# A change to a kernel

A Trainium2 kernel in raw Bass. Each change is traced through the code before it is run; then its result is given, and at the end why.

## The inputs

From the reference program:

~~~python
D_MODEL = 1024
BATCH = 1
SEQ = 128
DEPTH = 1
DEC_BATCH = 1
DEC_SEQ = 512
PAST_LEN = 128
GRID_W = 64
N_DIFF_HEADS = 4
DIFF_HEAD_DIM = 64
ATT_WIDTH = N_DIFF_HEADS * 2 * DIFF_HEAD_DIM
N_FOURIER_GROUPS = 4
FOURIER_GROUP_DIM = 128
FOURIER_WIDTH = N_FOURIER_GROUPS * FOURIER_GROUP_DIM
MIX_WIDTH = ATT_WIDTH + FOURIER_WIDTH
IN_WIDTH = 3 * ATT_WIDTH + FOURIER_WIDTH
ROPE_BASE = 10000.0
Q_BLOCK = 128
N_PEER_HEADS = 8
PEER_KEY_DIM = 256
N_KEYS = 128
N_EXPERTS = N_KEYS * N_KEYS
PEER_TOPK = 16
TOKEN_BLOCK = 128
EPS = 1e-6
kernel_name = "hybrid_diffattn_fnet_peer_dit_step"
_drawn_inputs = setup_inputs
def setup_inputs(seed: int = 0) -> dict:
    key = jax.random.key(seed)
    ks = jax.random.split(key, 24)
    f32 = jnp.float32
    nrm = lambda k, shp, sc: jax.random.normal(k, shp, f32) * sc
    D = D_MODEL
    cshape = (DEC_BATCH, DEPTH, PAST_LEN, N_DIFF_HEADS, 2 * DIFF_HEAD_DIM)
    return {
        "x_prompt": nrm(ks[0], (BATCH, SEQ, D), 1.0),
        "x_sample": nrm(ks[1], (DEC_BATCH, DEC_SEQ, D), 1.0),
        "cache_k": nrm(ks[2], cshape, 1.0),
        "cache_v": nrm(ks[3], cshape, 1.0),
        "c": nrm(ks[4], (DEC_BATCH, D), 1.0),
        "c_ctx": nrm(ks[5], (D,), 1.0),
        "w_mod": nrm(ks[6], (DEPTH, D, 6 * D), D ** -0.5),
        "b_mod": nrm(ks[7], (DEPTH, 6 * D), 0.01),
        "norm1_g": 1.0 + nrm(ks[8], (DEPTH, D), 0.05),
        "w_in": nrm(ks[9], (DEPTH, D, IN_WIDTH), D ** -0.5),
        "lam_q1": nrm(ks[10], (DEPTH, DIFF_HEAD_DIM), 0.1),
        "lam_k1": nrm(ks[11], (DEPTH, DIFF_HEAD_DIM), 0.1),
        "lam_q2": nrm(ks[12], (DEPTH, DIFF_HEAD_DIM), 0.1),
        "lam_k2": nrm(ks[13], (DEPTH, DIFF_HEAD_DIM), 0.1),
        "subln_g": 1.0 + nrm(ks[14], (DEPTH, 2 * DIFF_HEAD_DIM), 0.05),
        "w_fourier": nrm(ks[15], (DEPTH, N_FOURIER_GROUPS, FOURIER_GROUP_DIM, FOURIER_GROUP_DIM), FOURIER_GROUP_DIM ** -0.5),
        "w_out": nrm(ks[16], (DEPTH, MIX_WIDTH, D), MIX_WIDTH ** -0.5),
        "norm2_g": 1.0 + nrm(ks[17], (DEPTH, D), 0.05),
        "w_query": nrm(ks[18], (DEPTH, D, N_PEER_HEADS * PEER_KEY_DIM), D ** -0.5),
        "sub_keys": nrm(ks[19], (DEPTH, N_PEER_HEADS, 2, N_KEYS, PEER_KEY_DIM // 2), (PEER_KEY_DIM // 2) ** -0.5),
        "expert_u": nrm(ks[20], (DEPTH, N_EXPERTS, D), D ** -0.5),
        "expert_v": nrm(ks[21], (DEPTH, N_EXPERTS, D), 0.5),
        "final_g": 1.0 + nrm(ks[22], (D,), 0.05),
    }
def setup_inputs(seed=0):
    import zlib
    import numpy as np
    out = dict(_drawn_inputs(seed))
    spreads = {}
    factors = {'lam_q1': 5.712}
    for name, (base, spread) in spreads.items():
        noise = np.random.default_rng([zlib.crc32(name.encode()), seed]).standard_normal(out[name].shape)
        drawn = base * np.exp(spread * noise) if base else spread * noise
        out[name] = __import__('jax').numpy.asarray(drawn.astype(out[name].dtype))
    for name, factor in factors.items():
        out[name] = (out[name] * factor).astype(out[name].dtype)
    return out
~~~

## The kernel

This version passes the check below. Parts that the changes do not touch are left out, as marked.

~~~python
import math
from contextlib import ExitStack
import numpy as np
import concourse.bass as bass
from concourse import mybir
ds = bass.ds
P = 128
D = 1024
KD = D // P
NBLK = 5
NSMP = 4
H = 4
DH = 64
NC = 512
HC = NC // 2
# ... lines 16 to 20 left out
PH = 8
TOPK = 16
NCAND = 80
NKEY = 128
SLOTS = PH * TOPK
LAM_INIT = 0.8 - 0.6 * math.exp(-0.3 * 0)
EPS = 1e-6
NEG = -3.0e38
WRING = 3
NB1 = NKEY
NDEN = 3
# ... lines 32 to 37 stand in the diff
ORDER = (1, 2, 3, 4, 0)
FIN = (4, 0, 1, 2, 3)
QUAD = 4
QUADS = P // QUAD
HALFQ = QUADS // 2
HT2 = NBLK * P // 2
QJOBS = PH * 4
GROUPS = PH * NBLK // 2
SPAN = 32
SPANQ = SPAN // QUAD
GCUT = (0, 8, PAIRS)
TWICE = PAIRS // 2
# ... lines 50 to 54 left out
def chunk_order():
# ... lines 56 to 59 left out
    return {name: i for i, name in enumerate(order)}
# ... lines 61 to 105 left out
def program(nc, xall, condT, w_mod, b_mod, norm1_g, w_in, lam4, subln_g, w_fourier, w_out, norm2_g,
# ... lines 107 to 112 left out
    with ctx:
        def sb(name, shape, dt=f32):
            return ctx.enter_context(nc.sbuf_tensor(name, shape, dt))
        def sem(name):
            return ctx.enter_context(nc.semaphore(name))
        ident = sb("ident", [P, P])
# ... lines 119 to 129 left out
        idx = sb("idx", [P, 2, SLOTS], u32)
        idxn = sb("idxn", [P, 2, RR], u32)
        gates = sb("gates", [P, 2, SLOTS])
        dots = sb("dots", [P, 2, SLOTS])
        sel = sb("sel", [P, 2, SLOTS])
        gsum = sb("gsum", [P, 2, PH])
        rhs_more = sb("rhs_more", [P, QUAD, NKEY])
        XO, G2O, MO, BO, WO, CO = 0, 5120, 7168, 13312, 18432, 35840
        ARENA = 51200
        with ExitStack() as over:
            def laid(name, shape, dt):
                return over.enter_context(nc.sbuf_tensor(name, shape, dt))
# ... lines 142 to 162 left out
        def cutout(lo, n, rows=slice(0, P)):
            return arena[rows, lo:lo + n] if lo < WO else arena_w[rows, lo - WO:lo - WO + n]
        X = cutout(XO, 5120).rearrange("p (b d) -> p b d", b=NBLK)
        fstage = cutout(XO + 2560, 2048).rearrange("p (r m n) -> p r m n", r=2, m=2)
        Wt = cutout(XO, 1280).rearrange("p (r n) -> p r n", r=2)
        probs = cutout(XO + 1280, 2560).rearrange("p (r m n) -> p r m n", r=2, m=2)
        junk = cutout(BO, D)
        chunk = cutout(WO, WRING * KD * NC).rearrange("p (r k n) -> p r k n", r=WRING, k=KD)
        H1 = X
        H2 = [cutout(BO, D)] + [cutout(WO + (MOD_CH + IN_CH) % WRING * KD * NC + b * D, D) for b in range(NSMP - 1)]
        H2.append(cutout(CO + 14336, D))
        mixT = cutout(WO + WRING * KD * NC, 5120).rearrange("p (k t) -> p k t", k=KD)
        G2 = cutout(G2O, 2048).rearrange("p (c d) -> p c d", c=2)
        M = cutout(MO, 6144).rearrange("p (c w d) -> p c w d", c=2, w=3)
        SC2, SH2, G1 = range(3)
        qT2 = cutout(MO, 4 * NBLK * P).rearrange("p (i j t) -> p i j t", i=2, j=2)
        keys = cutout(MO + 4 * NBLK * P, 2048).rearrange("p (g n) -> p g n", g=16)
        wq_in = [cutout(CO + 10240, KD * NC).rearrange("p (k n) -> p k n", k=KD)] + [chunk[:, r] for r in (0, 2, 1)]
        wq_hi = [wq_hi_even, wq_hi_odd] * 2
        wq_lo = [wq_lo_first[:, :, :]] + [w_lo[:, r] for r in (0, 2, 1)]
        gbuf = cutout(WO, NKEY * P).rearrange("p (c i t) -> p c i t", c=2, t=HB)
        lhs1 = [cutout(lo + w * 512, 512).rearrange("p (t n) -> p t n", t=QUAD)
# ... lines 185 to 191 stand in the diff
        pos = cutout(XO + 2560, 640).bitcast(u32).rearrange("p (b h j) -> p b h j", b=NBLK, h=PH)
        cand = cutout(XO + 3200, 2 * NCAND).rearrange("p (h n) -> p h n", h=2)
        cand2 = cutout(XO + 3360, 2 * NCAND).rearrange("p (h n) -> p h n", h=2)
        rest = cutout(XO + 3520, 512).rearrange("p (i j n) -> p i j n", i=2, j=2)
        idxf = cutout(XO + 3520, 128).bitcast(bf16).rearrange("p (w j h) -> p w j h", h=PH, w=2)
        ranks = cutout(XO + 3648, 128).bitcast(bf16).rearrange("p (w n) -> p w n", w=2)
        far, rowf, colf, lowf = [cutout(XO + lo, 64).bitcast(bf16) for lo in (3776, 3840, 3904, 3968)]
        posb = cutout(XO + 4032, 128).bitcast(u32).rearrange("p (h j) -> p h j", h=PH)
# ... lines 200 to 206 stand in the diff
        n2high = cutout(WO + 16384 + 5 * P, P // 2).bitcast(bf16)
        def by_rank(t):
            return t.rearrange("p h j -> p j h")
        def spread(t):
            return t.rearrange("p (j h) -> p j h", h=PH)
        accS = cutout(XO, 2 * D).rearrange("p (s d) -> p s d", s=2)
        h2row = (H2[4], H2[0])
        V_in = cutout(BO + 1024, 2 * D).rearrange("p (j d) -> p j d", j=2)
        rows_under = sb("rows_under", [P, 6, D])
        late = sb("late", [P, (NBLK + 1) * D])
# ... lines 217 to 223 left out
        V_hi, V_lo = [[t[:, :, lo:lo + P] for lo in (0, P + TD)] for t in (hT_hi, hT_lo)]
        rowr = [rows_under[:, r, :] for r in range(6)] + [cutout(BO + 3072 + r * D, D) for r in range(2)]
# ... lines 226 to 252 left out
        gates_d = nc.dram_tensor("gates_scratch", (PAIRS, P, 2 * NDEN, 2, HB), f32, kind="Internal").ap()
        ps = ctx.enter_context(nc.psum_tensor("ps", [P, 8, NC], f32))
        s_x = sem("s_x"); s_cond = sem("s_cond"); s_const = sem("s_const"); s_bmod = sem("s_bmod")
        s_gbc = sem("s_gbc"); s_kc = sem("s_kc"); s_vc = sem("s_vc"); s_rope = sem("s_rope")
        s_dft = sem("s_dft"); s_wq = [sem(f"s_wq{i}") for i in range(4)]; s_keys = sem("s_keys"); s_fing = sem("s_fing")
        s_chunk = [sem(f"s_chunk{i}") for i in range(WRING)]
        s_chunk_used = sem("s_chunk_used")
        s_xr = [sem(f"s_xr{b}") for b in range(NBLK)]
        s_out = sem("s_out")
        s_set = sem("s_set"); s_exps = sem("s_exps"); s_sil = sem("s_sil")
        s_lamsum = sem("s_lamsum"); s_lamexp = sem("s_lamexp"); s_lam = sem("s_lam")
        s_fill1 = sem("s_fill1"); s_hthi = sem("s_hthi"); s_whi = sem("s_whi"); s_wlo = sem("s_wlo"); s_wused = sem("s_wused"); s_act1 = sem("s_act1"); s_dve1 = sem("s_dve1")
        s_rows = sem("s_rows"); s_bc = sem("s_bc")
        s_sq1 = sem("s_sq1"); s_var1 = sem("s_var1"); s_rstd1 = sem("s_rstd1"); s_h1 = sem("s_h1"); s_mod2 = sem("s_mod2")
        s_dftr = sem("s_dftr"); s_fly = sem("s_fly")
        s_scores = sem("s_scores"); s_amax = sem("s_amax"); s_exp = sem("s_exp"); s_w = sem("s_w")
        s_wT = sem("s_wT"); s_wTc = sem("s_wTc"); s_pv = sem("s_pv"); s_praw = sem("s_praw"); s_asq = sem("s_asq"); s_avar = sem("s_avar")
        s_arstd = sem("s_arstd"); s_att = sem("s_att"); s_attT = sem("s_attT"); s_mix = sem("s_mix")
        s_fill2 = sem("s_fill2"); s_h2hi = sem("s_h2hi"); s_dve2 = sem("s_dve2")
        s_qhi = sem("s_qhi"); s_qlo = sem("s_qlo"); s_qlop = sem("s_qlop"); s_qfill = sem("s_qfill"); s_qev = sem("s_qev"); s_score = sem("s_score"); s_taken = sem("s_taken")
        s_x1 = sem("s_x1"); s_sq2 = sem("s_sq2"); s_var2 = sem("s_var2"); s_rstd2 = sem("s_rstd2"); s_h2 = sem("s_h2")
# ... lines 274 to 280 stand in the diff
        s_vin = [sem(f"s_vin{i}") for i in range(2)]
        s_gin = [sem(f"s_gin{i}") for i in range(2)]
        s_uhi = sem("s_uhi"); s_ulo = sem("s_ulo"); s_vhi = sem("s_vhi"); s_vlo = sem("s_vlo")
        s_a = sem("s_a"); s_ge = sem("s_ge"); s_c = sem("s_c"); s_chi = sem("s_chi"); s_clo = sem("s_clo")
        s_v = sem("s_v")
        s_row = [sem(f"s_row{i}") for i in range(RR)]
        s_used = sem("s_used"); s_gelu = sem("s_gelu"); s_coef = sem("s_coef")
        s_x2 = sem("s_x2"); s_sq3 = sem("s_sq3"); s_var3 = sem("s_var3"); s_rstd3 = sem("s_rstd3"); s_y = sem("s_y")
        s_step = sem("s_step"); s_setp = sem("s_setp")
        CHUNK = chunk_order()
        DFT_C = MOD_CH + IN_CH
# ... lines 292 to 308 left out
        def _(sp):
            for i in range(CHUNKS):
# ... lines 311 to 314 left out
                if i < DFT_C:
                    kind, at = list(CHUNK)[i]
                    c = at if kind == "mod" else [IN_COL[x] for x in ("k", "q", "v", "f")][at]
                    src = (w_mod_v if kind == "mod" else w_in_v)[:, :, c * NC:(c + 1) * NC]
                elif i == DFT_C:
                    src = dft_seq_d[:, :, 0, :]
                else:
                    c = i - OUT_C
                    src = w_out_v[:, :, c * NC:(c + 1) * NC]
                sp.dma_start(dftS if i == DFT_C else chunk[:, i % WRING], src).then_inc(s_chunk[i % WRING], 16)
# ... lines 325 to 357 left out
            sp.wait_ge(s_score, PH * NBLK)
# ... lines 359 to 361 left out
            for b in range(1, NDEN + 1):
                for half in range(2):
                    sp.wait_ge(s_gev, QUADS * (b - 1) + QUADS // 2 * (half + 1))
# ... lines 365 to 398 left out
            at = [GCUT[1] // 2] + [2 * NBLK + 3 * b for b in range(NBLK + 1)] + [TWICE]
            for b in range(NBLK + 1):
# ... lines 401 to 403 left out
                else:
                    sp.dma_start(fing, final_g.unsqueeze(0).broadcast_to([P, D])).then_inc(s_fing, 16)
# ... lines 406 to 411 left out
        def _(pool):
# ... lines 413 to 439 left out
            def stage_rows(k, i, g, count):
                at = (2 * i + g) * RR
                src = idx[:, k, at:at + RR] if isinstance(i, int) else idx[:, k, ds(at, RR)]
                pool.tensor_copy(idxn[:, g, :], src).then_inc(s_ix, 1)
                pool.wait_ge(s_ix, 2 * i + g + count + 1)
                pool.sem_inc(s_staged, 1)
            def fetch(table, i, g, count, row, first):
                if first and row == 0:
                    pool.wait_ge(s_gout[0], 16 * NDEN)
# ... lines 449 to 451 left out
                if first and row == 6:
                    pool.wait_ge(s_gq, QUADS * NDEN)
# ... lines 454 to 467 left out
            def gate_rows(b, p):
                q = (b - 1) * QUADS + p
                if p == AIDED:
                    pool.wait_ge(s_selT, b)
                if q >= RR1:
                    pool.wait_ge(s_gq, q - RR1 + 1)
                for t in range(QUAD):
                    at = p * QUAD + t
                    ins = pool.tensor_scalar(rhs1[AIDED][:, t, :], iota[:, :], selT[:, b % 2, 0, at:at + 1],
                                             selT[:, b % 2, 1, at:at + 1], ALU.is_equal, ALU.mult)
                ins.then_inc(s_rhs1p, 1)
            pool.wait_ge(s_mix, NBLK)
            pool.tensor_scalar(slope, iota[:, :], -2.0, None, ALU.mult).then_inc(s_tab, 1)
            pool.tensor_tensor(n2, iota[:, :], iota[:, :], ALU.mult).then_inc(s_tab, 1)
            pool.wait_ge(s_tab, 2)
            pool.tensor_copy(n2high, n2).then_inc(s_tab, 1)
            pool.wait_ge(s_tab, 3)
            pool.tensor_tensor(n2low, n2, n2high, ALU.subtract).then_inc(s_tab, 1)
            pool.tensor_scalar(n2top, n2high, ident[:, 96:97], None, ALU.mult).then_inc(s_tab, 1)
            pool.wait_ge(s_tab, 5)
            pool.tensor_scalar(n2low, n2low, ident[:, 97:98], None, ALU.mult).then_inc(s_tab, 1)
            pool.wait_ge(s_tab, 6)
            pool.tensor_tensor(n2rows, n2top, n2low, ALU.add).then_inc(s_tab, 1)
            pool.wait_ge(s_tab, 7)
# ... lines 492 to 497 left out
            for ci in (2, 3):
# ... lines 499 to 503 left out
                if ci == 2:
                    pool.tensor_tensor(curve[0:32], token_of(0), by_key(slope[0:32]), ALU.mult).then_inc(s_curve, 1)
                    pool.wait_ge(s_curve, 1)
            for i, lo in enumerate((32, 64)):
                pool.tensor_copy(curve[lo:lo + SPAN], token_of(lo)).then_inc(s_curve, 1)
                pool.wait_ge(s_curve, 2 + i)
            pool.tensor_copy(curve[96:128], by_key(n2rows[96:128])).then_inc(s_curve, 1)
            pool.wait_ge(s_curve, 4)
            pool.wait_ge(s_qfill, 24)
            pool.memset(stack[96:128], 1.0).then_inc(s_curve, 1)
            pool.wait_ge(s_curve, 5)
# ... lines 515 to 517 left out
            pool.wait_ge(s_idx, 1)
# ... lines 519 to 524 left out
            pool.memset(cutout(XO, 2 * D), 0.0).then_inc(s_acc0, 1)
            with pool.Fori(1, SLOTS // 16) as i:
                sixteen(expert_u, 0, i, 0)
            pool.wait_ge(s_idx, 2)
# ... lines 529 to 535 left out
        def _(act):
            act.dma_start(cond[:, :, :], condT).then_inc(s_cond, 16)
            act.dma_start(bmod, b_mod).then_inc(s_bmod, 16)
            act.dma_start(ident[:, :], ident_d).then_inc(s_const, 16)
            act.dma_start(lamv[:, :, :], lam4.unsqueeze(0).broadcast_to([P, 4, DH])).then_inc(s_const, 16)
            act.dma_start(gsub[:, :], subln_g.unsqueeze(1)).then_inc(s_const, 16)
            act.dma_start(gbc[:, 0, :], norm1_g.unsqueeze(0).broadcast_to([P, D])).then_inc(s_gbc, 16)
            act.dma_start(gbc[:, 1, :], norm2_g.unsqueeze(0).broadcast_to([P, D])).then_inc(s_gbc, 16)
# ... lines 544 to 550 left out
            for b in range(NBLK):
                if b:
                    act.wait_ge(s_sq1, b)
                act.activation(junk, X[:, b], ACT.Square, accum_out=ss[:, b:b + 1]).then_inc(s_sq1, 1)
# ... lines 555 to 560 left out
            def mod_out(j):
                src = bank1("mod", j)
                if j >= 2:
                    act.wait_ge(s_bc, 4 * (j - 1))
                act.copy(rows[:, j % 2, :], src[:, 0:HC]).then_inc(s_rows, 1)
# ... lines 566 to 573 left out
            def weights_high(ci):
                i = CHUNK["in", ci]
                act.wait_ge(s_chunk[i % WRING], 16 * (i // WRING + 1))
                for k in range(KD):
# ... lines 578 to 581 left out
                    act.copy(w_hi[ci][:, k, :], chunk[:, i % WRING, k, :]).then_inc(s_whi, 1)
            def rows_high(b):
                for half in range(2):
                    src = bank1("hT", b, half).rearrange("p (k t) -> p k t", k=4)
                    act.copy(HT_hi[:, 4 * half:4 * half + 4, b * P:(b + 1) * P], src).then_inc(s_hthi, 1)
# ... lines 587 to 596 left out
            for ci, c in enumerate(("k", "q")):
                if ci:
                    between(1)
                for b in range(NBLK):
                    if b == 0:
# ... lines 602 to 604 left out
                        act.copy(heads[:, 0, :], bank1("z", c, 0)).then_inc(s_act1, 1)
# ... lines 606 to 608 left out
                    else:
                        dst = kT if c == "k" else qT
                        at = (b - 1) * P if c == "q" or b == 1 else b * P
# ... lines 612 to 620 left out
            for b in range(NBLK):
# ... lines 622 to 624 left out
                act.copy(V[:, vb, :], bank1("z", "v", b)).then_inc(s_act1, 1)
# ... lines 626 to 630 left out
            for b in range(NBLK):
                act.copy(F[:, b, :], bank1("z", "f", b)).then_inc(s_act1, 1)
            act.copy(fold[:, 0], bank1("fold", 0).rearrange("p (g n) -> p g n", g=4)).then_inc(s_act1, 1)
            units = [(s, g) for s in range(2) for g in range(4)]
            def mix_out(u):
                s, g = u
                src = bank1("fmix", s, g)
                if s == 0:
                    act.copy(mixT[:, 4 + g, 0:P], src[:, 0:P]).then_inc(s_act1, 1)
                else:
                    act.copy(mixT[:, 4 + g, P:NBLK * P].rearrange("p (q r) -> p r q", r=4),
                             src.rearrange("p (r q) -> p r q", r=4)).then_inc(s_act1, 1)
            for i, u in enumerate(units):
                src = bank1("fa", *u)
                if u[0]:
                    act.copy(by_rest(i, 0), src.rearrange("p (r m q) -> p r m q", r=2, m=2)).then_inc(s_act1, 1)
                else:
                    act.copy(fstage[:, i % 2, 0, 0:P], src[:, 0:P]).then_inc(s_act1, 1)
# ... lines 649 to 664 left out
            def weights_out(i):
# ... lines 666 to 669 left out
                if b == 0:
                    act.copy(WtT[:, i % 2, 0, :], ps[:, 4, 0:P]).then_inc(s_wTc, 1)
                else:
                    act.copy(WtT[:, i % 2, 0:4, :], ps[:, 4, :].rearrange("p (s n) -> p s n", s=4))
                    act.copy(WtT[:, i % 2, 4, :], ps[:, 5, 0:P]).then_inc(s_wTc, 1)
            def values_out(b):
# ... lines 676 to 678 left out
                act.copy(att[b % 2], ps[:, 6, :]).then_inc(s_praw, 1)
# ... lines 680 to 707 left out
            def square2(b):
                act.wait_ge(s_x1, 2 * (b + 1))
                act.activation(H2[b], X[:, b], ACT.Square, accum_out=ss[:, b:b + 1]).then_inc(s_sq2, 1)
            def query_high(ci, ks):
                act.wait_ge(s_wq[ci], 16)
                for k in ks:
                    act.copy(wq_hi[ci][:, k, :], wq_in[ci][:, k, :]).then_inc(s_qhi, 1)
            def turned_high(b):
                for half in range(2):
                    i = B2.pos["h2T", b, half]
                    act.wait_ge(s_fill2, i + 1)
                    act.copy(hT_hi[:, 4 * half:4 * half + 4, b * P:(b + 1) * P],
                             ps[:, i % 8, :].rearrange("p (k t) -> p k t", k=4)).then_inc(s_h2hi, 1)
# ... lines 721 to 732 left out
            for m in range(QJOBS):
                h, z_, w = m // 4, m // 2 % 2, m % 2
                act.wait_ge(s_qfill, m + 1)
                if h >= 2:
                    act.wait_ge(s_score, NBLK * (h - 1))
                act.copy(qT2[:, h % 2, w, z_ * HT2:(z_ + 1) * HT2], ps[:, 4 + m % 4, 0:HT2]).then_inc(s_qev, 1)
                if m % 8 < 4 and m < 24:
                    query_high(m // 8 + 1, range(m % 8 * 2, m % 8 * 2 + 2))
            def one_hot(q):
                act.wait_ge(s_diff, q + 1)
                if q >= LR:
# ... lines 744 to 749 stand in the diff
            def sel_out(b):
                act.wait_ge(s_selfill, b)
                act.copy(selT[:, b % 2], ps[:, 0, 0:2 * P].rearrange("p (w t) -> p w t", w=2)).then_inc(s_selT, 1)
            def share_exps(n):
                act.wait_ge(s_top, n + 1)
                act.activation(top[:, n], top[:, n], ACT.Exp).then_inc(s_gexp, 1)
            def split_u(n, r, k):
                act.wait_ge(s_uin[r], 16 * k)
                act.copy(U_hi[:, r], U_in[:, r]).then_inc(s_uhi, 1)
            def split_v(n, r, k, first):
                act.wait_ge(s_vin[r], 16 * k)
                if not first:
# ... lines 762 to 767 stand in the diff
                one_hot(q)
            for q in range(NDEN * QUADS):
                b, p = q // QUADS + 1, q % QUADS
                if b >= 2 and p in (0, HALFQ):
                    act.wait_ge(s_gout[p // HALFQ], 16 * (b - 1))
                act.wait_ge(s_gq, q + 1)
                at = p % HALFQ * QUAD
                act.copy(gbuf[:, p // HALFQ, :, at:at + QUAD],
                         ps[:, 2 + q % 4, :].rearrange("p (t n) -> p n t", t=QUAD)).then_inc(s_gev, 1)
                if q + LR - 1 < NDEN * QUADS:
# ... lines 778 to 784 stand in the diff
                if b == NDEN and p == 12:
                    share_exps(b)
                if b == NDEN and p in (10, 14):
                    split_u(p // 14, p // 14, 1)
                if b == NDEN and p == 18:
                    split_v(0, 0, 1, True)
            share_exps(NDEN + 1)
            def experts(i, first, last):
                for j in range(2):
                    n = i * 2 + j
                    act.wait_ge(s_a, n + 1)
                    if not first:
                        act.wait_ge(s_clo, n - 1)
                    act.activation(act_t[:, j], ps[:, j, 0:TD], ACT.Gelu).then_inc(s_ge, 1)
# ... lines 799 to 801 left out
                    act.copy(C_hi[:, j], act_t[:, j]).then_inc(s_chi, 1)
                    if not (last and j):
                        split_v(n + 1, 1 - j, i + 1 + j, first and j == 0)
# ... lines 805 to 807 left out
            act.wait_ge(s_gout[0], 16 * NDEN)
            act.wait_ge(s_gout[1], 16 * (NDEN - 1))
# ... lines 810 to 827 left out
            for n, b in enumerate(FIN):
                act.wait_ge(s_x2, n + 1)
                dst = accS[:, SPARSE.index(b)] if b in SPARSE else tmp2[b - 1]
                act.activation(dst, XF[:, b], ACT.Square, accum_out=ss[:, b:b + 1]).then_inc(s_sq3, 1)
        @block.vector
        def _(dve):
            steps = [0]
            def link(ins):
                steps[0] += 1
                ins.then_inc(s_step, 1)
                dve.wait_ge(s_step, steps[0])
            def note1(ins):
                steps[0] += 1
                ins.then_inc(s_step, 1)
# ... lines 842 to 849 left out
            dve.tensor_tensor(sil[:, :, :, 0], cond[:, :, :], sig, ALU.mult).then_inc(s_sil, 1)
            dve.wait_ge(s_const, 48)
            link(dve.tensor_tensor(lamv[:, 0:2, :], lamv[:, 0:2, :], lamv[:, 2:4, :], ALU.mult))
            dve.tensor_reduce(lam[:, 0:2], lamv[:, 0:2, :], AX.X, ALU.add).then_inc(s_lamsum, 1)
# ... lines 854 to 856 left out
            dve.tensor_scalar(lam[:, 7:8], gsub[:, :], 1.0 - LAM_INIT, None, ALU.mult).then_inc(s_lam, 1)
            dve.wait_ge(s_sq1, NBLK)
            dve.tensor_scalar(ss[:, :], ss[:, :], 1.0 / D, EPS, ALU.mult, ALU.add).then_inc(s_var1, 1)
# ... lines 860 to 865 left out
            def normalised(b):
# ... lines 867 to 869 left out
                dve.tensor_tensor(H1[:, b], H1[:, b], M1[:, c, 1, :], ALU.add).then_inc(s_h1, 1)
# ... lines 871 to 874 left out
            def rope(c, b):
# ... lines 876 to 890 left out
                for w in range(2):
                    sw = sin[:, :, w, :].unsqueeze(1).broadcast_to([P, 8, 2, 16])
                    ins = dve.tensor_tensor(t1[:, :, :, w, :], zu[:, :, :, 1 - w, :], sw, ALU.mult)
                steps[0] += 1
                ins.then_inc(s_step, 1)
                dve.wait_ge(s_step, steps[0])
                dve.tensor_tensor(out, ropet[:, 0, :], ropet[:, 1, :], ALU.add).then_inc(s_dve1, 1)
# ... lines 898 to 903 left out
            def rows_low(b):
                for half in range(2):
                    dve.wait_ge(s_hthi, 2 * b + half + 1)
                    at = (slice(None), slice(4 * half, 4 * half + 4), slice(b * P, (b + 1) * P))
                    dve.tensor_tensor(HT_lo[at], ps[:, B1.pos[("hT", b, half)] % 8, :].rearrange("p (k t) -> p k t", k=4),
                                      HT_hi[at].bitcast(f32), ALU.subtract).then_inc(s_dve1, 1)
# ... lines 910 to 945 left out
            half = note1(dve.tensor_tensor(F[:, 3], F[:, 1], F[:, 3], ALU.subtract))
            blocks_in(4)
            dve.tensor_tensor(pairs13, F[:, 2], F[:, 4], ALU.add)
            half = note1(dve.tensor_tensor(F[:, 4], F[:, 2], F[:, 4], ALU.subtract))
            dve.wait_ge(s_step, half)
# ... lines 951 to 954 left out
            for i, u in enumerate(units):
                src = bank1("fb", *u)
                if i >= 2:
                    dve.wait_ge(s_fill1, B1.pos[("fmix",) + units[i - 2]] + 1)
                if u[0]:
                    dve.tensor_copy(by_rest(i, 1), src.rearrange("p (r m q) -> p r m q", r=2, m=2)).then_inc(s_dve1, 1)
                else:
                    dve.tensor_copy(fstage[:, i % 2, 1, 0:P], src[:, 0:P]).then_inc(s_dve1, 1)
# ... lines 963 to 976 left out
            def combine(i):
# ... lines 978 to 982 left out
                dve.scalar_tensor_tensor(out=Wt[:, i % 2, 0:n_], in0=probs[:, i % 2, 1, 0:n_], scalar=asum[:, i % 2, 1:2],
                                         in1=Wt[:, i % 2, 0:n_], op0=ALU.mult, op1=ALU.add).then_inc(s_w, 1)
            def att_var(b):
                dve.wait_ge(s_asq, H * (b + 1))
                dve.tensor_scalar(ss4[:, 0, :], ss4[:, 0, :], 1.0 / P, EPS, ALU.mult, ALU.add).then_inc(s_avar, 1)
            def att_norm(b):
                dve.wait_ge(s_arstd, b + 1)
                a = att[b % 2].rearrange("p (h e) -> p h e", h=H)
                dve.tensor_tensor(a, a, ss4[:, 1, :].unsqueeze(2).broadcast_to([P, H, P]), ALU.mult).then_inc(s_att, 1)
# ... lines 992 to 1007 left out
            def make_h2(b):
                c = min(b, 1)
                dve.wait_ge(s_sq2, b + 1)
                dve.tensor_scalar(ss[:, b:b + 1], ss[:, b:b + 1], 1.0 / D, EPS, ALU.mult, ALU.add).then_inc(s_var2, 1)
# ... lines 1012 to 1014 left out
                dve.tensor_tensor(H2[b], H2[b], M[:, c, SH2, :], ALU.add).then_inc(s_h2, 1)
            def merge(b, half):
# ... lines 1017 to 1020 left out
                src = bank2("merge", b, half)
                dve.tensor_tensor(H2[b][:, cols], src, M[:, c, G1, cols], ALU.mult).then_inc(s_dve2, 1)
                dve.wait_ge(s_dve2, B2.emptied(B2.pos[("merge", b, half)])[1])
                dve.tensor_tensor(X[:, b, cols], X[:, b, cols], H2[b][:, cols], ALU.add).then_inc(s_x1, 1)
            def turned_low(b):
                for half in range(2):
                    dve.wait_ge(s_h2hi, 2 * b + half + 1)
                    at = (slice(None), slice(4 * half, 4 * half + 4), slice(b * P, (b + 1) * P))
                    dve.tensor_tensor(hT_lo[at], bank2("h2T", b, half).rearrange("p (k t) -> p k t", k=4),
                                      hT_hi[at].bitcast(f32), ALU.subtract).then_inc(s_dve2, 1)
# ... lines 1031 to 1058 left out
            def note(ins):
                steps[0] += 1
                ins.then_inc(s_step, 1)
                return steps[0]
            quads = [0]
            def gate_quads(b, count):
                for _ in range(count if b else 0):
                    gate_rows(b, quads[0] % QUADS)
                    quads[0] += 2 if quads[0] % RR1 == AIDED - 1 else 1
# ... lines 1068 to 1076 left out
            def pair_first(n, g):
                for hh in range(2):
                    dve.wait_ge(s_step, made[hh])
                    made[hh] = note(dve.max(top[:, n, 2 * g + hh, 0:8], cand[:, hh, :]))
            def pair_rest(n, g):
                for hh in range(2):
                    dve.wait_ge(s_step, made[hh])
# ... lines 1084 to 1086 left out
            def pair_second(n, g):
                for hh in range(2):
                    dve.wait_ge(s_step, made[hh])
                    made[hh] = note(dve.max(top[:, n, 2 * g + hh, 8:16], cand2[:, hh, :]))
            def pair_last(n, g):
                for hh in range(2):
                    dve.wait_ge(s_step, made[hh])
                    made[hh] = note(dve.max_index(pos[:, n, 2 * g + hh, 8:16], top[:, n, 2 * g + hh, 8:16], cand2[:, hh, :]))
            def key_tops(i, paired):
                chains = [(c, w) for c in (2 * i, 2 * i + 1) for w in range(2)]
                def at(c, w):
# ... lines 1098 to 1108 left out
                for k, (c, w) in enumerate(chains):
                    values, _, others, bank = at(c, w)
                    dve.wait_ge(s_step, done[k])
# ... lines 1112 to 1119 left out
                for k, (c, w) in enumerate(chains):
                    values, _, others, _ = at(c, w)
                    dve.wait_ge(s_step, done[k])
                    done[k] = note(dve.max(values[:, 8:16], others))
                if paired:
                    pair_rest(*paired)
                for k, (c, w) in enumerate(chains):
                    values, places_, others, _ = at(c, w)
                    dve.wait_ge(s_step, done[k])
                    done[k] = note(dve.max_index(places_[:, 8:16], values[:, 8:16], others))
# ... lines 1130 to 1132 left out
            def select(n, bd=0, share=(0, 0, 0, 0)):
                b = ORDER[n]
                link(dve.tensor_copy(gsum[:, 1, :], top[:, n, :, 0]))
                dve.tensor_tensor(top[:, n], top[:, n],
                                  gsum[:, 1, :].unsqueeze(2).broadcast_to([P, PH, TOPK]),
                                  ALU.subtract).then_inc(s_top, 1)
                link(dve.tensor_copy(idxf, besti[:, n].rearrange("p h w j -> p w j h")))
                dve.tensor_scalar(posb[:, :, :], pos[:, n], 3, None, ALU.logical_shift_right)
                link(dve.tensor_scalar(pos[:, n], pos[:, n], 7, None, ALU.bitwise_and))
                link(dve.scalar_tensor_tensor(out=spread(far), in0=by_rank(posb[:, :, :]), scalar=9.0, in1=by_rank(pos[:, n]),
                                              op0=ALU.is_equal, op1=ALU.mult))
                dve.tensor_scalar(spread(rowf), by_rank(posb[:, :, :]), -1.0, 0.0, ALU.add, ALU.max)
                dve.tensor_scalar(spread(colf), by_rank(posb[:, :, :]), 1.0, 8.0, ALU.is_equal, ALU.mult)
# ... lines 1146 to 1179 stand in the diff
                    dve.wait_ge(s_selT, b)
                q = (b - 1) * QUADS + p
                if q >= RR1:
                    dve.wait_ge(s_gq, q - RR1 + 1)
                for t in range(QUAD):
                    at = p * QUAD + t
                    ins = dve.tensor_scalar(rhs1[q % RR1][:, t, :], iota[:, :], selT[:, b % 2, 0, at:at + 1],
                                            selT[:, b % 2, 1, at:at + 1], ALU.is_equal, ALU.mult)
                ins.then_inc(s_rhs1, 1)
            def choose(n, bd, pairs_share, select_share, weights_share):
                pair_sums(n, 3)
                gate_quads(bd, pairs_share)
                pair_first(n, 3)
                gate_quads(bd, pairs_share)
                pair_rest(n, 3)
                pair_second(n, 3)
                pair_last(n, 3)
                dve.wait_ge(s_step, made[1])
# ... lines 1198 to 1205 stand in the diff
                dve.wait_ge(s_vhi, n + 1)
                dve.tensor_tensor(V_lo[r], V_in[:, r].rearrange("p (k n) -> p k n", k=KD), V_hi[r].bitcast(f32),
                                  ALU.subtract).then_inc(s_vlo, 1)
            dve.wait_ge(s_out, 32)
            dve.wait_ge(s_spill, 16 * NBLK)
            dve.tensor_copy(identb, ident[:, :])
            query_low(1, range(KD))
            for i in range(GROUPS):
                key_tops(i, (i % NBLK, i // NBLK - 1) if i >= NBLK else None)
            choose(0, 0, 0, 0, (0, 0))
            choose(1, 1, 2, 3, (2, 6))
# ... lines 1217 to 1221 left out
            gate_quads(3, 6)
            choose(4, 0, 0, 0, (0, 0))
            def experts(turn, g, last, row):
# ... lines 1225 to 1227 left out
                for j in range(2):
# ... lines 1229 to 1231 left out
                    dve.tensor_tensor(sums, sums, weights[:, j], ALU.mult).then_inc(s_c, 1)
# ... lines 1233 to 1242 left out
            def dot_row(k):
                def go(i, q):
                    dve.wait_ge(s_row[q], 16 * (i + 1))
                    at = (i - 16 * k) * 8 + q
                    dst = dots[:, k, at:at + 1] if isinstance(at, int) else dots[:, k, ds(at, 1)]
                    dve.scalar_tensor_tensor(out=rowr[q], in0=rowr[q], scalar=1.0, in1=h2row[k],
                                             op0=ALU.mult, op1=ALU.mult, accum_out=dst).then_inc(s_used, 1)
                return go
            def add_row(k):
                def go(i, q):
                    dve.wait_ge(s_row[q], 16 * (i + 1))
                    dve.wait_ge(s_used, i * 8 + q)
                    at = (i - 32 - 16 * k) * 8 + q
                    c = dots[:, k, at:at + 1] if isinstance(at, int) else dots[:, k, ds(at, 1)]
                    dve.scalar_tensor_tensor(out=accS[:, k], in0=rowr[q], scalar=c, in1=accS[:, k],
                                             op0=ALU.mult, op1=ALU.add).then_inc(s_used, 1)
                return go
            def coefs(k):
                dve.wait_ge(s_gelu, k + 1)
                dve.tensor_tensor(dots[:, k, :], dots[:, k, :], gates[:, 1 - k, :], ALU.mult).then_inc(s_coef, 1)
                dve.wait_ge(s_coef, k + 1)
            def residual(n):
# ... lines 1265 to 1277 left out
                dve.tensor_tensor(XF[:, b], XF[:, b], a, ALU.add).then_inc(s_x2, 1)
            def norm3(n):
# ... lines 1280 to 1283 left out
                dve.tensor_scalar(ss[:, b:b + 1], ss[:, b:b + 1], 1.0 / D, EPS, ALU.mult, ALU.add).then_inc(s_var3, 1)
                dve.wait_ge(s_rstd3, n + 1)
                dve.scalar_tensor_tensor(out=XF[:, b], in0=XF[:, b], scalar=rstd[:, b:b + 1], in1=fing,
                                         op0=ALU.mult, op1=ALU.mult).then_inc(s_y, 1)
# ... lines 1288 to 1310 left out
        def _(pe):
# ... lines 1312 to 1322 left out
            def modulation(j):
# ... lines 1324 to 1334 left out
                for q in range(4):
                    at = q // 2 * HC
# ... lines 1337 to 1547 left out
            def query(m):
# ... lines 1549 to 1555 left out
                for k in range(KD):
# ... lines 1557 to 1560 left out
                    last = products3(ps[:, 4 + m % 4, 0:HT2], wq_hi[ci][:, k, cols], wq_lo[ci][:, k, cols],
# ... lines 1562 to 1567 left out
                    elif k == KD - 1:
                        last.then_inc(s_qfill, 1)
            for m in range(QJOBS):
                query(m)
                if m == 1:
                    turned(4)
            for n in range(NBLK):
                score((PH - 1) * NBLK + n)
            def stack_fill(b):
                pe.wait_ge(s_key2, b)
                if b > 1:
                    pe.wait_ge(s_stack, b - 1)
                for g in range(4):
                    for c in range(3):
# ... lines 1582 to 1594 stand in the diff
                    pe.wait_ge(s_stack, b)
                if q >= 2:
                    pe.wait_ge(s_lhs1, q - 1)
                nc.tensor.matmul(ps[:, 6 + q % 2, :], stack[:, b % 2, p // SPANQ, :],
                                 curve[:, p % SPANQ].rearrange("p t n -> p (t n)"), start=True, stop=True).then_inc(s_diff, 1)
            def dense_gates(q):
                pe.wait_ge(s_lhs1, q + 1)
                if q % RR1 == AIDED:
                    pe.wait_ge(s_rhs1p, q // RR1 + 1)
                else:
                    pe.wait_ge(s_rhs1, q // RR1 * AIDED + q % RR1 + 1)
                if q >= 4:
                    pe.wait_ge(s_gev, q - 3)
                for t in range(QUAD):
                    last = nc.tensor.matmul(ps[:, 2 + q % 4, t * P:(t + 1) * P], lhs1[q % LR][:, t, :],
                                            rhs1[q % RR1][:, t, :], start=True, stop=True)
                last.then_inc(s_gq, 1)
# ... lines 1612 to 1617 stand in the diff
                differences(q)
            for q in range(NDEN * QUADS):
# ... lines 1620 to 1626 stand in the diff
            def scores_u(n, j, first):
                pe.wait_ge(s_ulo, n + 1)
                if not first:
                    pe.wait_ge(s_ge, n - 1)
                for k in range(KD):
                    last = products3(ps[:, j, 0:TD], U_hi[:, j, k, :], U_lo[:, j, k, :],
                                     hT_hi[:, k, P:P + TD], hT_lo[:, k, P:P + TD], k == 0, k == KD - 1)
                last.then_inc(s_a, 1)
            def sums_v(n, j, start, stop):
                pe.wait_ge(s_clo, n + 1)
                pe.wait_ge(s_vlo, n + 1)
                for b in range(NDEN):
                    tok = slice(b * P, (b + 1) * P)
                    for half in range(2):
                        col = slice(half * 4, (half + 1) * 4)
                        last = products3(ps[:, 2 + 2 * b + half, :], C_hi[:, j, tok], C_lo[:, j, tok],
                                         V_hi[j][:, col, :], V_lo[j][:, col, :], start, stop)
                last.then_inc(s_v, 1)
            def experts(i, first, last):
# ... lines 1646 to 1651 left out
            pe.wait_ge(s_gev, QUADS * NDEN)
# ... lines 1653 to 1659 left out
def _constants():
    ident = np.eye(P, dtype=np.float32)
# ... lines 1662 to 1678 left out
def kernel(**inputs):
# ... lines 1680 to 1682 left out
    ident, cos, sin, seq, ch = _constants()
# ... lines 1684 to 1707 left out
~~~

## The check

Each version is built for the chip and then run in the instruction-level simulator with its race detector on. The run must end, and the outputs must be finite and agree with the reference within bounds. A version can fail by a data race, a semaphore race, a deadlock, NaN or inf, wrong values, a read of memory that it has not written, or a refusal by the build. The simulator fills memory that was never written with NaN and refuses most reads of bytes that still belong to an earlier tile.

## Change 1, to the kernel above

~~~diff
--- before.py
+++ after.py
@@ -32,6 +32,7 @@
 TD = NDEN * P
 PAIRS = NB1 // 2
 SPARSE = (4, 0)
+LATE_PICK = 4
 RPB = 4
 RR = 8
 SEG = NB1 // 4
@@ -185,7 +186,7 @@
                 for lo in (WO + 16384, CO + 12288) for w in range(2)]
         rhs1 = [cutout(CO + 13312 + w * 512, 512).rearrange("p (t n) -> p t n", t=QUAD) for w in range(2)] + [rhs_more[:, :, :],
                 cutout(BO + 3072, 512).rearrange("p (t n) -> p t n", t=QUAD)]
-        onehot = cutout(BO + 4096, 1024).bitcast(bf16).rearrange("p (j s) -> p j s", j=TOPK)
+        onehots = [cutout(lo, 1024).bitcast(bf16).rearrange("p (j s) -> p j s", j=TOPK) for lo in (BO + 4096, MO + 3072)]
         besti = cutout(XO, 1280).bitcast(u32).rearrange("p (b h w j) -> p b h w j", b=NBLK, h=PH, w=2)
         best = cutout(XO + 1280, 640).rearrange("p (r b h w j) -> p r b h w j", r=2, b=NBLK, h=2, w=2)
         top = cutout(XO + 1920, 640).rearrange("p (b h j) -> p b h j", b=NBLK, h=PH)
@@ -200,7 +201,7 @@
         selT = cutout(XO + 4160, 512).rearrange("p (i j t) -> p i j t", i=2, j=2)
         key2 = cutout(XO + 4672, 192).bitcast(bf16).rearrange("p (c n) -> p c n", c=3)
         identb = cutout(XO + 4864, 64).bitcast(bf16)
-        square = cutout(BO + 4096, P)
+        square = cutout(XO + 4928, P)
         stack = cutout(BO + 3584, 512).bitcast(bf16).rearrange("p (b g n) -> p b g n", b=2, g=4)
         curve = cutout(CO + 10240, 2048).bitcast(bf16).rearrange("p (q t n) -> p q t n", q=SPANQ, t=QUAD)
         slope, n2, n2low, n2rows, n2top = [cutout(WO + 16384 + i * P, P) for i in range(5)]
@@ -274,7 +275,7 @@
         s_top = sem("s_top"); s_gexp = sem("s_gexp"); s_idx = sem("s_idx"); s_gate = sem("s_gate")
         s_staged = sem("s_staged"); s_ix = sem("s_ix")
         s_spill = sem("s_spill"); s_xf = sem("s_xf")
-        s_selT = sem("s_selT"); s_selfill = sem("s_selfill"); s_diff = sem("s_diff"); s_key2 = sem("s_key2"); s_stackfill = sem("s_stackfill"); s_stack = sem("s_stack"); s_curve = sem("s_curve"); s_tab = sem("s_tab"); s_lhs1 = sem("s_lhs1"); s_rhs1 = sem("s_rhs1"); s_rhs1p = sem("s_rhs1p")
+        s_selT = sem("s_selT"); s_selfill = sem("s_selfill"); s_diff = sem("s_diff"); s_key2 = sem("s_key2"); s_eqs = sem("s_eqs"); s_picked = sem("s_picked"); s_keysq = sem("s_keysq"); s_keysq0 = sem("s_keysq0"); s_stackfill = sem("s_stackfill"); s_stack = sem("s_stack"); s_curve = sem("s_curve"); s_tab = sem("s_tab"); s_lhs1 = sem("s_lhs1"); s_rhs1 = sem("s_rhs1"); s_rhs1p = sem("s_rhs1p")
         s_gq = sem("s_gq"); s_gev = sem("s_gev"); s_gout = [sem(f"s_gout{i}") for i in range(2)]
         s_gpart = [sem(f"s_gpart{i}") for i in range(len(GCUT) - 1)]; s_acc0 = sem("s_acc0")
         s_uin = [sem(f"s_uin{i}") for i in range(2)]
@@ -744,6 +745,15 @@
                     act.wait_ge(s_gq, q - LR + 1)
                 act.activation(lhs1[q % LR], ps[:, 6 + q % 2, :].rearrange("p (t n) -> p t n", t=QUAD),
                                ACT.Relu, bias=1.0, scale=-1.0).then_inc(s_lhs1, 1)
+            def key_squares(n):
+                act.wait_ge(s_picked, 2 * n + 2)
+                if n:
+                    act.wait_ge(s_stackfill, n)
+                    act.wait_ge(s_key2, n)
+                act.copy(key2[:, 0, :], ps[:, 0, 256:384]).then_inc(s_keysq0, 1)
+                act.activation(square, ps[:, 0, 256:384], ACT.Square).then_inc(s_keysq0, 1)
+                act.wait_ge(s_keysq0, 2 * n + 2)
+                act.copy(key2[:, 1, :], square).then_inc(s_keysq, 1)
             def stack_out(b):
                 act.wait_ge(s_stackfill, b)
                 act.copy(stack[0:96, b % 2], ps[0:96, 1, :].rearrange("p (g n) -> p g n", g=4)).then_inc(s_stack, 1)
@@ -762,6 +772,7 @@
                     act.wait_ge(s_v, n - 1)
                 act.copy(V_hi[r], V_in[:, r].rearrange("p (k n) -> p k n", k=KD)).then_inc(s_vhi, 1)
             share_exps(0)
+            key_squares(0)
             stack_out(1)
             sel_out(1)
             for q in range(LR - 1):
@@ -778,7 +789,9 @@
                     one_hot(q + LR - 1)
                 if b < NDEN and p == 12:
                     share_exps(b)
-                if b < NDEN and p == 25:
+                if b < NDEN and p == 23:
+                    key_squares(b)
+                if b < NDEN and p == 27:
                     stack_out(b + 1)
                 if b < NDEN and p == 28:
                     sel_out(b + 1)
@@ -1146,34 +1159,48 @@
                 link(dve.tensor_tensor(spread(lowf), by_rank(pos[:, n]), spread(far), ALU.subtract))
                 dve.tensor_tensor(ranks[:, 0, :], rowf, far, ALU.add)
                 link(dve.tensor_tensor(ranks[:, 1, :], colf, lowf, ALU.add))
-                if n:
-                    dve.wait_ge(s_selfill, min(n, NDEN))
                 for w in range(2):
                     gate_quads(bd, share[2 * w])
+                    onehot = onehots[w if n < LATE_PICK else 0]
                     o4 = onehot.rearrange("p j (s h) -> p j s h", h=PH)
+                    if n and n < LATE_PICK:
+                        dve.wait_ge(s_picked, 2 * n - 1 + w)
+                    elif w == 0:
+                        dve.wait_ge(s_picked, 2 * LATE_PICK)
                     link(dve.tensor_tensor(o4, spread(ranks[:, w, :]).unsqueeze(1).broadcast_to([P, TOPK, TOPK, PH]),
                                            places[:, :, :].unsqueeze(2).broadcast_to([P, TOPK, TOPK, PH]), ALU.is_equal))
-                    eqs = note(dve.tensor_tensor(o4, o4, idxf[:, w].unsqueeze(2).broadcast_to([P, TOPK, TOPK, PH]), ALU.mult))
-                    gate_quads(bd, share[2 * w + 1])
-                    dve.wait_ge(s_step, eqs)
+                    eqs = dve.tensor_tensor(o4, o4, idxf[:, w].unsqueeze(2).broadcast_to([P, TOPK, TOPK, PH]), ALU.mult)
+                    if n < LATE_PICK:
+                        eqs.then_inc(s_eqs, 1)
+                        gate_quads(bd, share[2 * w + 1])
+                        continue
+                    link(eqs)
                     for n_ in (8, 4, 2):
                         link(dve.tensor_tensor(onehot[:, 0:n_], onehot[:, 0:n_], onehot[:, n_:2 * n_], ALU.add))
                     link(dve.tensor_tensor(sel[:, w, :].rearrange("p (h s) -> p s h", h=PH), spread(onehot[:, 0]),
                                            spread(onehot[:, 1]), ALU.add))
+                if ORDER[n] in SPARSE and n >= LATE_PICK:
+                    choice_rows(n, sel[:, 0, :], sel[:, 1, :])
+            def choice_rows(n, first, second):
+                dve.scalar_tensor_tensor(out=idx[:, SPARSE.index(ORDER[n]), :], in0=first, scalar=float(NKEY), in1=second,
+                                         op0=ALU.mult, op1=ALU.add).then_inc(s_idx, 1)
+            def finish(n):
                 if n < NDEN:
-                    dve.tensor_copy(key2[:, 0, :], sel[:, 1, :])
-                    link(dve.tensor_tensor(square, sel[:, 1, :], sel[:, 1, :], ALU.mult))
-                    link(dve.tensor_copy(key2[:, 1, :], square))
+                    dve.wait_ge(s_keysq, n + 1)
                     dve.tensor_tensor(key2[:, 2, :], square, key2[:, 1, :], ALU.subtract).then_inc(s_key2, 1)
-                if b in SPARSE:
-                    dve.scalar_tensor_tensor(out=idx[:, SPARSE.index(b), :], in0=sel[:, 0, :], scalar=float(NKEY), in1=sel[:, 1, :],
-                                             op0=ALU.mult, op1=ALU.add).then_inc(s_idx, 1)
+                elif n < LATE_PICK:
+                    dve.wait_ge(s_picked, 2 * n + 2)
+                    dve.tensor_copy(sel[:, 1, :].rearrange("p (h j) -> p h j", h=PH), spread(ps[:, 0, 256:384]).rearrange("p j h -> p h j"))
+                    dve.wait_ge(s_step, note(dve.tensor_copy(sel[:, 0, :].rearrange("p (h j) -> p h j", h=PH),
+                                                             spread(ps[:, 0, 384:512]).rearrange("p j h -> p h j"))))
+                    choice_rows(n, sel[:, 0, :], sel[:, 1, :])
             def gate_weights(n):
                 b = ORDER[n]
                 dve.wait_ge(s_gexp, n + 1)
                 link(dve.tensor_reduce(gsum[:, 0, :], top[:, n], AX.X, ALU.add))
                 link(dve.reciprocal(gsum[:, 0, :], gsum[:, 0, :]))
-                dve.tensor_tensor(gates[:, min(b, 1), :].rearrange("p (h j) -> p h j", h=PH), top[:, n],
+                dve.tensor_tensor((spread(gates[:, 1, :]).rearrange("p j h -> p h j") if n < NDEN else
+                                   gates[:, min(b, 1), :].rearrange("p (h j) -> p h j", h=PH)), top[:, n],
                                   gsum[:, 0, :].unsqueeze(2).broadcast_to([P, PH, TOPK]), ALU.mult).then_inc(s_gate, 1)
             def gate_rows(b, p):
                 if p == 0:
@@ -1198,8 +1225,11 @@
                 select(n, bd, (select_share,) * 4)
                 gate_quads(bd, weights_share[0])
                 gate_weights(n)
+                finish(n)
                 gate_quads(bd, weights_share[1])
             def split_u(n, r):
+                if isinstance(n, int) and n == 1:
+                    dve.wait_ge(s_picked, 2 * LATE_PICK)
                 dve.wait_ge(s_uhi, n + 1)
                 dve.tensor_tensor(U_lo[:, r], U_in[:, r], U_hi[:, r].bitcast(f32), ALU.subtract).then_inc(s_ulo, 1)
             def split_v(n, r):
@@ -1582,13 +1612,25 @@
                         last = nc.tensor.matmul(ps[SPAN * c:SPAN * c + SPAN, 1, g * P:(g + 1) * P],
                                                 identb[:, SPAN * g:SPAN * g + SPAN], key2[:, c, :], start=True, stop=True)
                 last.then_inc(s_stackfill, 1)
+            def pick(n, w):
+                pe.wait_ge(s_eqs, 2 * n + w + 1)
+                if n and w == 0:
+                    pe.wait_ge(s_selT, n)
+                if n and w == 1:
+                    pe.wait_ge(s_keysq, n)
+                for j in range(TOPK):
+                    if w == 0 and n < NDEN:
+                        last = nc.tensor.matmul(ps[:, 0, 0:P], onehots[0][:, j, :], identb, start=(j == 0), stop=(j == TOPK - 1))
+                    else:
+                        at = 256 if w else 384
+                        last = nc.tensor.matmul(ps[:, 0, at:at + P], identb, onehots[w][:, j, :],
+                                                start=(j == 0), stop=(j == TOPK - 1))
+                last.then_inc(s_picked, 1)
             def selT_fill(b):
                 pe.wait_ge(s_gate, b)
                 if b > 1:
                     pe.wait_ge(s_selT, b - 1)
-                for w, src in enumerate((sel[:, 0, :], gates[:, 1, :])):
-                    last = nc.tensor.transpose(ps[:, 0, w * P:(w + 1) * P], src, ident[:, :])
-                last.then_inc(s_selfill, 1)
+                nc.tensor.transpose(ps[:, 0, P:2 * P], gates[:, 1, :], ident[:, :]).then_inc(s_selfill, 1)
             def differences(q):
                 b, p = q // QUADS + 1, q % QUADS
                 if p == 0:
@@ -1612,6 +1654,8 @@
             pe.wait_ge(s_qev, QJOBS)
             pe.wait_ge(s_taken, PH * NBLK)
             pe.wait_ge(s_curve, 5)
+            pick(0, 0)
+            pick(0, 1)
             stack_fill(1)
             selT_fill(1)
             for q in range(LR - 1):
@@ -1620,7 +1664,9 @@
                 dense_gates(q)
                 if q + LR - 1 < NDEN * QUADS:
                     differences(q + LR - 1)
-                if q % QUADS == 24 and q // QUADS + 1 < NDEN:
+                if q % QUADS in (16, 21):
+                    pick(q // QUADS + 1, (q % QUADS - 16) // 5)
+                if q % QUADS == 26 and q // QUADS + 1 < NDEN:
                     stack_fill(q // QUADS + 2)
                 if q % QUADS == 27 and q // QUADS + 1 < NDEN:
                     selT_fill(q // QUADS + 2)
~~~

### Trace

1. The diff, hunk by hunk.
- `LATE_PICK = 4` is added.
- `onehot` becomes `onehots`, at BO+4096 and MO+3072, 1024 fp32 columns each.
- `square` moves from BO+4096 to XO+4928, 128 columns.
- Semaphores `s_eqs`, `s_picked`, `s_keysq`, `s_keysq0` are added.
- ScalarE gains `key_squares(n)`: it reads bank 0 columns 256:384 and writes `key2[:, 0]`, `square`, `key2[:, 1]`. It runs before `stack_out(1)` and at p == 23; `stack_out` moves from 25 to 27.
- VectorE `select` drops the wait on `s_selfill`, waits on `s_picked`, increments `s_eqs`, and skips the j sum for n < 4.
- `choice_rows` and `finish` are split out. `finish(3)` reads bank 0 columns 256:512.
- `gates[:, 1]` is stored slot-major for n < 3.
- `choose` calls `finish(n)`; `split_u` gets a wait for n == 1.
- TensorE gains `pick(n, w)` into bank 0, called twice before the loop and at q % 32 of 16 and 21. `selT_fill` transposes only the gates; `stack_fill` moves from 24 to 26.

2. Space. `key2` is XO+4672..4864, `identb` XO+4864..4928, and the new `square` XO+4928..5056, inside the 5120 columns of XO. `onehots[1]` covers MO+3072..4096 and overlaps `keys` at MO+2560..4608. The score matmuls read `keys`. The body of `key_tops` that waits for the scores is partly left out, but every group of `key_tops` runs before `choose(0, ...)` and consumes score results. No fault shows here.

3. Operands of `pick`. `onehots[0][:, j, :]` and `identb` are bf16 [128, 128] in SBUF, and the output is fp32, 128 columns in bank 0. For w == 0 the product is the sum over j of the one-hot transposed, [slot, token]; for w == 1 it is [token, slot]. Each slot has one nonzero term of at most 127, exact in bf16. The operands are legal.

4. Slot order. Could `selT` mix two orders? `o4` is "p j (s h)", so picked slots are s-major. `key2[:, 0]` takes the same columns, and `spread(gates[:, 1, :]).rearrange("p j h -> p h j")` stores gates as j*8+h. `finish(3)` turns both halves back to h-major for `idx`, and n = 3 gates use the h-major branch. The orders agree.

5. Accumulation bits in bank 0. By the Trainium skill's PSUM page, a `first_mm` matmul clears the bits of the whole 2 KiB bank in its quadrants. The 16 matmuls of one `pick` are consecutive on TensorE, so no group is open when another starts. Finished data stays, since only bits are cleared.

6. Bank 0 readers against writers. `selT_fill(1)` comes after `stack_fill(1)`, which waits `s_key2` 1, which follows `s_keysq` 1, so `key_squares(0)` has finished reading. `pick(1, 0)` waits `s_selT` 1. `pick(1, 1)` waits `s_keysq` 1. These lines order the accesses.

7. The removed `s_selfill` wait also protected `gates[:, 1]`. Is it covered in `choose(1, 1, 2, 3, (2, 6))`? Its first `gate_quads` runs `gate_rows(1, 0)`, which waits `s_selT` 1, and `sel_out(1)` waited `s_selfill` 1. It is covered before `gate_weights(1)`. The calls for n = 2 and 3 stand in omitted lines.

8. `square` and `key2` reuse. `key_squares(n)` for n ≥ 1 waits `s_stackfill` n and `s_key2` n, so both prior readers are done. The read of `square` by its third instruction waits `s_keysq0` 2n+2, matching two increments per call.

9. Middle trip, n = 1: could `finish(1)` block the gates? VectorE makes rows 0..22, except the ones Pool makes, before `finish(1)`: 2+2+12+2 = 18 rows. ScalarE reaches p == 23 after `s_gq` 24, which needs only those and Pool's row 23. `pick(1, 1)` at q = 21 needs `s_eqs` 4, incremented after row 16. No cycle here, if this point is reached.

10. First trip, n = 0, in `select`. With w = 0 the buffer is `onehots[0]`, then:
`if n and n < LATE_PICK: dve.wait_ge(s_picked, 2 * n - 1 + w)`
`elif w == 0: dve.wait_ge(s_picked, 2 * LATE_PICK)`.
For n = 0 the first condition is falsy, because `n` is 0. The `elif` is then tested with w == 0 and is true. So `select(0)` emits a wait for `s_picked` ≥ 8 on VectorE before its first one-hot. The branch plainly also serves n = 4, where 8 is the right count.

11. Can `s_picked` reach 8 without VectorE? The only increment is `last.then_inc(s_picked, 1)` at the end of `pick`. The first call, `pick(0, 0)`, begins with `pe.wait_ge(s_eqs, 2 * n + w + 1)`, which is `s_eqs` ≥ 1. The only increment of `s_eqs` is `eqs.then_inc(s_eqs, 1)` in `select`, after the wait of step 10 on the same in-order queue. `s_picked` stays 0 and `s_eqs` stays 0.

12. Does anything let VectorE past? `choose(0, 0, 0, 0, (0, 0))` calls `select(0, 0, (0,)*4)`, so `gate_quads` adds nothing, and no conditional skips the wait. ScalarE then stops in `key_squares(0)` on `s_picked` ≥ 2, and Pool stops at the latest at `s_idx` 1, which needs `finish(3)`. TensorE, VectorE and ScalarE all stall.

13. The remaining places lie behind this point. `select(4)` waits `s_picked` 8 before reusing `onehots[0]`, and eight picks exist: two up front and six in the loop. The layout of `U_lo`, which the `split_u` wait concerns, is left out. None of these is met first.

14. Weighing. The cycle between `s_picked` ≥ 8 on VectorE and `s_eqs` ≥ 1 on TensorE at n = 0 is certain on every schedule. Neither the new operands nor the sizes give ground for an earlier refusal, and no unordered access was found before it. The forecast is a deadlock at the first `select`.

Verdict before the run: it deadlocks (chance of passing: 2 in 100).

### Result

The version deadlocked.

~~~text
DeadlockException: Deadlock detected!
simulate(): machine quiescent with 75 timeline(s) still parked — deadlock:
  core 0 I-1072: parked on SemWait { wait: SyncWait { sync_type: semaphore, id: 184, ant_name: Some("s_selT"), wait_mode: sem_ge_imm, wait_value: Some(1), wait_reg: None }, receive_overhead_ns: 35 }
  core 0 I-123: parked on SemWait { wait: SyncWait { sync_type: semaphore, id: 200, ant_name: Some("s_gev"), wait_mode: sem_ge_imm, wait_value: Some(16), wait_reg: None }, receive_overhead_ns: 0 }
  core 0 I-2402: parked on SemWait { wait: SyncWait { sync_type: semaphore, id: 189, ant_name: Some("s_picked"), wait_mode: sem_ge_imm, wait_value: Some(2), wait_reg: None }, receive_overhead_ns: 8 }
[cut]
~~~

## Trying a fix

Step 10 found it. The printed wait on `s_picked` for 2 is `key_squares(0)`; VectorE's wait for 8 must lie in the cut part. A repair can keep that wait for n = 4 and must spare n = 0; only this `elif` confuses the two.

~~~diff
--- before.py
+++ after.py
@@ -1166,5 +1166,5 @@
                     if n and n < LATE_PICK:
                         dve.wait_ge(s_picked, 2 * n - 1 + w)
-                    elif w == 0:
+                    elif n >= LATE_PICK and w == 0:
                         dve.wait_ge(s_picked, 2 * LATE_PICK)
                     link(dve.tensor_tensor(o4, spread(ranks[:, w, :]).unsqueeze(1).broadcast_to([P, TOPK, TOPK, PH]),
~~~

With the guard, `select(0)` reaches both `s_eqs` increments, `pick(0, 0)` and `pick(0, 1)` raise `s_picked` to 2, and `key_squares(0)` goes on. `select(4)` keeps its wait for 8, which eight picks supply. The later waits traced by hand form no cycle. The risk is a second fault behind the first: the shares of `choose` for n = 2 and 3 and whatever else overlays MO+3072 stand in left-out lines. Chance of passing: 85 in 100.

The patched version passed the check.

The run confirms that the guard removes the deadlock and that no second fault lay behind it in the simulator; the patched version was not run on a chip. The patch cures the fault and gives nothing up: `onehots`, `pick` and the wait for n = 4 all stay. The left-out shares for n = 2 and 3, and what else overlays MO+3072, remain unread, though the run passed with them.

## Why change 1 failed

The deciding rule: a wait for a count can pass only if enough increments to reach the count do not themselves depend on passing that wait. Before the change, `if n: dve.wait_ge(s_selfill, min(n, NDEN))` stood here and emitted nothing at n = 0. A chip would hang as well (not run): the hang page of the Trainium skill names unsatisfiable semaphore waits as a usual cause.

The trace in hindsight. The forecast was right and by the true cause. Steps 10 and 11 decided it: the falsy `n` and the two waits that need each other.

Recounted: 18 VectorE rows before `finish(1)`, `s_eqs` 4 after row 16, eight picks. The count of 18 follows from the shares alone; the row numbers assume that Pool makes every fourth row, since the values of `RR1` and `AIDED` are left out.

The pass of the patched version supports, for the simulator, the slot order of step 4 and the bank 0 order of step 6. Step 3 is too wide: `pick(3, 0)` fails `n < NDEN`, so with w == 0 it gives [token, slot] in columns 384:512, which `finish(3)` reads. Step 2 rested partly on left-out score waits, and step 7 left the n = 2 and 3 calls open.

To carry over. When a wait in an unrolled loop is split by `if n and ...` with an `elif` meant for the late trips, evaluate both branches at n = 0, and check that the count awaited can be reached without anything the waiting queue issues later.
